# A change to a kernel

A Trainium2 kernel in raw Bass. Each change is traced through the code before it is run; then its result is given, and at the end why.

## The inputs

From the reference program:

~~~python
D_MODEL = 1024
BATCH = 1
SEQ = 1024
DEPTH = 1
DEC_BATCH = 8
DEC_SEQ = 1
PAST_LEN = 4096
PAGE_SIZE = 128
MLA_HEADS = 8
Q_LORA = 384
KV_LORA = 256
QK_NOPE = 64
QK_ROPE = 32
V_HEAD = 64
Q_BLOCK = 128
RET_HEADS = 4
RET_DK = 128
RET_DV = 256
RET_CHUNK = 128
PEER_HEADS = 8
N_KEYS = 128
N_EXPERTS = N_KEYS * N_KEYS
PEER_DQ = 256
PEER_TOPK = 16
PEER_BLOCK = 128
ROPE_BASE = 10000.0
EPS = 1e-6
IN_WIDTH = Q_LORA + KV_LORA + QK_ROPE + 2 * RET_HEADS * RET_DK + 2 * RET_HEADS * RET_DV + 2 * D_MODEL
kernel_name = 'hybrid_mla_retention_peer_step'
_drawn_inputs = setup_inputs
def setup_inputs(seed: int = 0) -> dict:
    key = jax.random.key(seed)
    ks = jax.random.split(key, 24)
    f32 = jnp.float32
    n_pages = PAST_LEN // PAGE_SIZE
    n_phys = (DEC_BATCH * n_pages * 5) // 4
    def nrm(k, shape, scale):
        return jax.random.normal(k, shape, f32) * scale
    def gain(k, shape):
        return 1.0 + 0.02 * jax.random.normal(k, shape, f32)
    page_table = jax.random.permutation(ks[5], n_phys)[: DEC_BATCH * n_pages].reshape(DEC_BATCH, n_pages).astype(jnp.int32)
    return {
        'x_prompt': nrm(ks[0], (BATCH, SEQ, D_MODEL), 1.0),
        'x_sample': nrm(ks[1], (DEC_BATCH, DEC_SEQ, D_MODEL), 1.0),
        'cache_ckv': nrm(ks[2], (DEPTH, n_phys, PAGE_SIZE, KV_LORA), 1.0),
        'cache_krope': nrm(ks[3], (DEPTH, n_phys, PAGE_SIZE, QK_ROPE), 1.0),
        'state_ret': nrm(ks[4], (DEPTH, DEC_BATCH, RET_HEADS, RET_DK, RET_DV), RET_DK ** -0.5),
        'page_table': page_table,
        'attn_norm_g': gain(ks[6], (DEPTH, D_MODEL)),
        'w_in': nrm(ks[7], (DEPTH, D_MODEL, IN_WIDTH), D_MODEL ** -0.5),
        'q_norm_g': gain(ks[8], (DEPTH, Q_LORA)),
        'w_uq': nrm(ks[9], (DEPTH, Q_LORA, MLA_HEADS * (QK_NOPE + QK_ROPE)), Q_LORA ** -0.5),
        'kv_norm_g': gain(ks[10], (DEPTH, KV_LORA)),
        'w_uk': nrm(ks[11], (DEPTH, KV_LORA, MLA_HEADS, QK_NOPE), KV_LORA ** -0.5),
        'w_uv': nrm(ks[12], (DEPTH, KV_LORA, MLA_HEADS, V_HEAD), KV_LORA ** -0.5),
        'ret_norm_g': gain(ks[13], (DEPTH, RET_HEADS * RET_DV)),
        'w_oa': nrm(ks[14], (DEPTH, MLA_HEADS * V_HEAD, D_MODEL), (MLA_HEADS * V_HEAD) ** -0.5),
        'w_ob': nrm(ks[15], (DEPTH, RET_HEADS * RET_DV, D_MODEL), (RET_HEADS * RET_DV) ** -0.5),
        'w_out': nrm(ks[16], (DEPTH, D_MODEL, D_MODEL), D_MODEL ** -0.5),
        'ffn_norm_g': gain(ks[17], (DEPTH, D_MODEL)),
        'peer_w_q': nrm(ks[18], (DEPTH, D_MODEL, PEER_HEADS * PEER_DQ), D_MODEL ** -0.5),
        'peer_sub_keys': nrm(ks[19], (DEPTH, 2, PEER_HEADS, N_KEYS, PEER_DQ // 2), (PEER_DQ // 2) ** -0.5),
        'peer_u': nrm(ks[20], (DEPTH, N_EXPERTS, D_MODEL), D_MODEL ** -0.5),
        'peer_v': nrm(ks[21], (DEPTH, N_EXPERTS, D_MODEL), PEER_HEADS ** -0.5),
        'final_norm_g': gain(ks[22], (D_MODEL,)),
    }
def setup_inputs(seed=0):
    import zlib
    import numpy as np
    out = dict(_drawn_inputs(seed))
    spreads = {}
    factors = {'cache_krope': 2.79,
     'q_norm_g': 8.0,
     'kv_norm_g': 2.738,
     'ret_norm_g': 10.425,
     'final_norm_g': 7.679,
     'ffn_norm_g': 4.343}
    for name, (base, spread) in spreads.items():
        noise = np.random.default_rng([zlib.crc32(name.encode()), seed]).standard_normal(out[name].shape)
        drawn = base * np.exp(spread * noise) if base else spread * noise
        out[name] = __import__('jax').numpy.asarray(drawn.astype(out[name].dtype))
    for name, factor in factors.items():
        out[name] = (out[name] * factor).astype(out[name].dtype)
    return out
~~~

## The kernel

This version passes the check below. Parts that the changes do not touch are left out, as marked.

~~~python
from contextlib import ExitStack
import numpy as np
import concourse.bass as bass
from concourse import mybir
ALU = mybir.AluOpType
ACT = mybir.ActivationFunctionType
F32 = mybir.dt.float32
I32 = mybir.dt.int32
U32 = mybir.dt.uint32
AX = mybir.AxisListType.X
ds = bass.ds
P = 128
EPS = 1e-6
ROPE_BASE = 10000.0
TOPK = 16
NEG = -1e30
# ... lines 17 to 21 left out
        self.sem, self.per = sem, per
    def wait(self, eng, t, k=None):
        value = t * self.per + (self.per if k is None else k)
        if isinstance(value, int) and value <= 0:
            return
        eng.wait_ge(self.sem, value)
class Link:
    def __init__(self, sem):
        self.sem, self.k = sem, 0
# ... lines 31 to 34 left out
    def mark(self, ins):
        ins.then_inc(self.sem, 1)
        self.k += 1
    def join(self, eng):
        eng.wait_ge(self.sem, self.k)
class Jobs:
    def __init__(self, filled, drained, order, banks, blocks, before=None):
        self.filled, self.drained, self.banks, self.before, self.blocks = filled, drained, banks, before, blocks
# ... lines 43 to 47 left out
    def bank(self, t, name, i=0):
        return self.banks[(self.at[t, name] + i) % len(self.banks)]
    def may_fill(self, pe, t, name, i=0):
        j = self.at[t, name] + i
        if self.before is not None and j < len(self.banks):
            pe.wait_ge(self.before.drained, self.before.total)
        if j >= len(self.banks):
            pe.wait_ge(self.drained, j + 1 - len(self.banks))
    def wait_filled(self, eng, t, name, i=0):
        assert name not in self.blocks
        eng.wait_ge(self.filled, self.fills[t, name] + i + 1)
    def wait_drained(self, eng, t, name, i=0):
        if t >= 0:
            eng.wait_ge(self.drained, self.at[t, name] + i + 1)
def program(nc, a, out, const):
    _, SEQ, D = a["x_prompt"].shape
    NB = a["x_sample"].shape[0]
    _, NPHYS, PAGE, KVL = a["cache_ckv"].shape
    ROPE = a["cache_krope"].shape[3]
    _, _, RH, RDK, RDV = a["state_ret"].shape
    NPAGES = a["page_table"].shape[1]
    QL = a["q_norm_g"].shape[1]
    NH = a["w_uk"].shape[2]
    NOPE = a["w_uk"].shape[3]
    VH = a["w_uv"].shape[3]
    _, _, PH, NK, PD = a["peer_sub_keys"].shape
    assert PAGE == P and NK == P and PD == P and RDK == P and D == 1024 and NB == 8
    HD = NOPE + ROPE
    T = SEQ // P
    KC = D // P
    QC = QL // P
    SCALE = float(HD) ** -0.5
# ... lines 80 to 104 left out
    for t, part in order:
# ... lines 106 to 111 left out
    with ExitStack() as ctx:
        def sb(name, words, dt=F32):
            return ctx.enter_context(nc.sbuf_tensor(name, [P, words], dt))
        def sem(name):
            return ctx.enter_context(nc.semaphore(name))
        def signal(name, per=1):
            return Signal(sem(name), per)
        def grid(ap, n):
            return ap.rearrange("p (a b) -> p a b", a=n)
        ident = sb("ident", P)
# ... lines 122 to 127 left out
        decay_t = sb("decay_t", RH * P)
        q_decay = sb("q_decay", RH * P)
# ... lines 130 to 138 left out
        KV = sb("KV", max(NH * SEQ, NPAGES * KVL) + max(T * NH * VH, NPAGES * ROPE + 3072))
        VAT = max(NH * SEQ, NPAGES * KVL)
# ... lines 141 to 155 left out
        WK = sb("WK", max(4 * D, NPAGES * P) + 8)
        sc = [WK[:, 0:D], WK[:, 3 * D:4 * D]]
        pt = WK[:, D:2 * D]
        maskb = WK[:, 2 * D:3 * D]
        xn2 = maskb
        xload = WK[:, 3 * D:4 * D]
        oa = WK[:, 3 * D:4 * D]
        rqk = WK[:, 3 * D:4 * D]
        rqt, rqd, rkt, kd = (WK[:, i * 512:(i + 1) * 512] for i in range(4))
        at = WK[:, 3 * D:3 * D + 512]
        wide = sb("wide", 2 * D)
        t2, oret = wide[:, 0:D], wide[:, D:2 * D]
        qb = sb("qb", NH * HD)
# ... lines 169 to 172 left out
        stat = sb("stat", 16)
        nr = sb("nr", 48)
        mx, nmx, sums = sb("mx", NH), sb("nmx", NH), sb("sums", NH)
# ... lines 176 to 185 left out
        i0, i1 = sb("i0", P), sb("i1", P)
        gs = sb("gs", 2 * PH)
        cuts = [0]
        def cut(words):
            cuts.append(cuts[-1] + words)
# ... lines 191 to 208 stand in the diff
        p_sel = decay_t[:, 2 * P:2 * P + NB + TOPK]
        p_tmp = decay_t[:, 3 * P:4 * P]
        p_idf, p_wt, p_dots, p_ga, p_gb, p_coef = (q_decay[:, i * PH:(i + 1) * PH] for i in range(6))
        p_selc = q_decay[:, P:P + PH * NB]
        p_id = pe_id[T % 2][:, 0:PH]
        p_x = t2
        p_u = [rows[:, i * D:(i + 1) * D] for i in range(4)] + [WK[:, i * D:(i + 1) * D] for i in range(4)]
        p_v = [KV[:, i * D:(i + 1) * D] for i in range(7)] + [xt[:, :]]
        PS = ctx.enter_context(nc.psum_tensor("PS", [P, 8 * 512], F32))
        bank = [PS[:, i * 512:(i + 1) * 512] for i in range(8)]
# ... lines 219 to 237 left out
        A = Jobs(sem("act_filled"), sem("act_drained"), a_order, bank[0:3], blocks)
        DJ = Jobs(sem("dve_filled"), sem("dve_drained"),
                 [(t, n, c) for t in range(T) for n, c in (("retA", 1), ("stateU", 1), ("score", NH), ("out", 2), ("pscore", 2))],
                 [PS[:, 4 * 512:6 * 512]], blocks)
        KJ = Jobs(sem("keys_filled"), sem("keys_drained"), [(0, "keys", 4)], bank[0:4], blocks)
        s_names = [("xT", 2), ("linA", NA), ("qlT", 1), ("ckT", 1), ("rqT", 1), ("uq", NU), ("qnT", 1), ("qrT", 1),
                   ("ukT", 4), ("qabs", 1), ("rg", 2), ("bT", 2), ("ob", 2), ("ovT", 1), ("oa", 2), ("gate", 4),
                   ("mT", 2), ("x2T", 2), ("wq", 4), ("pqT", 4)]
        AS = Jobs(sem("s_act_filled"), sem("s_act_drained"), [(0, n, c) for n, c in s_names], bank[0:2], blocks, A)
        DS = Jobs(sem("s_dve_filled"), sem("s_dve_drained"), [(0, "out", 2), (0, "pscore", 2)], [PS[:, 4 * 512:6 * 512]],
# ... lines 248 to 280 left out
        NPAIR = PH * TOPK
        on_pe = []
        for n in range(T * NPAIR):
            turn = (n + LAG) % NPAIR // 2
            busy = n + LAG < (T - 1) * NPAIR and any(a <= turn < b for a, b in VECTOR_TURNS)
# ... lines 286 to 293 left out
        turn_of = {turn: i for i, turn in enumerate(turns)}
# ... lines 295 to 320 left out
        s_state_new = signal("s_state_new")
        s_state_stored = [sem(f"s_state_stored{i}") for i in range(3)]
        s_masked = signal("s_masked", 2)
        s_outer = signal("s_outer")
        s_oret = signal("s_oret")
        s_zero = sem("s_zero")
# ... lines 327 to 338 stand in the diff
        s_rowm = signal("s_rowm")
        s_diff = signal("s_diff")
# ... lines 341 to 348 stand in the diff
        s_pv_new = signal("s_pv_new")
        s_osc = signal("s_osc")
        s_ot_filled = signal("s_ot_filled")
        s_ota = signal("s_ota")
        s_ov_filled = sem("s_ov_filled")
# ... lines 354 to 408 left out
                sp_blocks(sp, t + 1, "linA")
        def sp_store_y(sp, t, n=P):
            y_ready.wait(sp, t)
            dst = (out["y_p"][0][ds(t * P, P), :] if n == P else out["y_s"].rearrange("b s d -> (b s) d"))
            sp.dma_start(dst, xr[t % 2][0:n, :]).then_inc(y_stored, 16)
# ... lines 414 to 419 stand in the diff
        def s_state_buf(b):
            at_ = VAT + NPAGES * ROPE + b % 3 * RH * RDV
            return KV[:, at_:at_ + RH * RDV]
        def sp_sample(sp):
# ... lines 424 to 427 left out
            def load_pages(g):
                _, numbers = nc.values_load_multi_w_load_instructions(
                    pages_reg[0:1, 4 * g:4 * g + 4], engines=[mybir.EngineType.SP], min_val=0, max_val=NPHYS - 1)
                if g >= PAGE_SLOTS:
                    sp.wait_ge(s_pv.sem, g - PAGE_SLOTS + 1)
                for k, page in enumerate(numbers):
                    sp.dma_start(page_at(g)[:, k * KVL:(k + 1) * KVL],
                                 a["cache_ckv"][0][ds(page, 1)].rearrange("o p c -> (o p) c")).then_inc(s_pages[g % PAGE_SLOTS], 16)
                    sp.dma_start(krope_at(g)[:, k * ROPE:(k + 1) * ROPE],
                                 a["cache_krope"][0][ds(page, 1)].rearrange("o p c -> (o p) c")).then_inc(s_pages[g % PAGE_SLOTS], 16)
            for b in range(2):
                load_state(b)
            for b in range(NB):
                if b + 2 < NB:
                    s_oret.wait(sp, b - 1)
                    if b >= 1:
                        sp.wait_ge(s_state_stored[(b + 2) % 3], 16 * ((b + 2) // 3))
                    load_state(b + 2)
                for c in range(NCH):
                    if c * NB // NCH == b:
                        load_pages(c)
                s_state_new.wait(sp, b)
                sp.dma_start(out["ret_s"][0][b:b + 1].rearrange("o h d e -> d (o h) e"),
                             s_state_buf(b).rearrange("p (h e) -> p h e", h=RH)).then_inc(s_state_stored[b % 3], 16)
# ... lines 452 to 456 left out
            for i in range(3):
                sp.wait_ge(s_state_stored[i], 16 * len(range(i, NB, 3)))
            for g in range(NCH, NB * NCH):
                load_pages(g)
            sp.wait_ge(s_pv.sem, NB * NCH - 4)
        @block.sync
        def _(sp):
            n = 0
            for dst, src in ((ident[:, :], const["ident"]), (decay_t[:, :], const["decay"]), (q_decay[:, :], const["q_decay"]),
# ... lines 466 to 498 left out
            for i in range(3):
                sp.wait_ge(s_state_stored[i], 16 * len(range(i, NB, 3)))
# ... lines 501 to 638 left out
                        last = nc.tensor.matmul(DD.bank(tj, "score", h)[:, i:i + w], qt[0:HD, h * P:(h + 1) * P],
                                                key_t[0:HD, h, i:i + w], start=True, stop=True)
# ... lines 641 to 712 left out
        def pe_sample(pe):
            q_roped.wait(pe, T)
            AS.may_fill(pe, 0, "qnT")
            for h in range(NH):
                last = nc.tensor.transpose(AS.bank(0, "qnT")[0:NOPE, h * NB:(h + 1) * NB], qb[0:NB, h * HD:h * HD + NOPE],
                                           ident[0:NB, 0:NB])
            last.then_inc(AS.filled, 1)
            AS.may_fill(pe, 0, "qrT")
            for h in range(NH):
                nc.tensor.transpose(AS.bank(0, "qrT")[0:ROPE, h * NB:(h + 1) * NB], qb[0:NB, h * HD + NOPE:(h + 1) * HD],
                                    ident[0:NB, 0:NB])
            krope_ready.wait(pe, T)
            nc.tensor.transpose(AS.bank(0, "qrT")[0:ROPE, NH * NB:(NH + 1) * NB], knat[0:NB, NOPE:HD],
                                ident[0:NB, 0:NB]).then_inc(AS.filled, 1)
            pe.wait_ge(DJ.drained, DJ.total)
            heads_normed.wait(pe, T - 1)
            def outer(b):
                s_masked.wait(pe, b, 1)
                for h in range(RH):
                    last = nc.tensor.matmul(PS[:, 4 * 512 + h * RDV:4 * 512 + (h + 1) * RDV], kmb[b % 2][0:NB, h * P:(h + 1) * P],
# ... lines 733 to 746 left out
            for i in range(4):
                AS.may_fill(pe, 0, "ukT", i)
                for k in range(4):
                    g = 4 * i + k
                    last = nc.tensor.transpose(AS.bank(0, "ukT", i)[0:NOPE, k * P:(k + 1) * P],
                                               uk[:, (g % 2) * 512 + (g // 2) * NOPE:(g % 2) * 512 + (g // 2 + 1) * NOPE], ident[:, :])
                last.then_inc(AS.filled, 1)
            AS.wait_drained(pe, 0, "ukT", 3)
            AS.may_fill(pe, 0, "qabs")
            for g in range(2 * NH):
                last = nc.tensor.matmul(AS.bank(0, "qabs")[:, ((g % 2) * NH + g // 2) * NB:((g % 2) * NH + g // 2 + 1) * NB],
                                        ukt[0:NOPE, g * P:(g + 1) * P],
                                        psq[0:NOPE, (g // 2) * NB:(g // 2 + 1) * NB], start=True, stop=True)
            last.then_inc(AS.filled, 1)
# ... lines 761 to 780 stand in the diff
                        bank[6][0:1, 420:420 + NH],
                        t2[:, (3 + part) * P + b:(3 + part) * P + b + 1] if part < 2 else nkr[0:ROPE, b:b + 1],
# ... lines 783 to 828 stand in the diff
                                                stop=(c == NCH - 1 and j > 0))
                    last.then_inc(s_pv.sem, 1)
                if b == 0:
# ... lines 832 to 846 stand in the diff
                    last = nc.tensor.matmul(bank[6][0:NB, h * VH:(h + 1) * VH], ota[:, (c * NH + h) * NB:(c * NH + h + 1) * NB],
                                            uv[:, c * 512 + h * VH:c * 512 + (h + 1) * VH], start=(c == 0), stop=(c == 1))
            last.then_inc(s_ov_filled, 1)
        ukt = WK[:, 0:2 * NH * P]
        psq = rt
# ... lines 852 to 868 left out
        def _(pe):
            pe.wait_ge(const_in, 16 * CONST_LOADS)
            pe.wait_ge(setup_in, 16)
            for i in range(4):
                transposes(KJ, 0, pe, "keys", i, [rows[:, (4 * i + k) * P:(4 * i + k + 1) * P] for k in range(4)])
            pe.wait_ge(KJ.drained, 4)
# ... lines 875 to 884 left out
            nc.tensor.transpose(bank[3][:, 0:NB], p_owner, ident[0:NB, 0:NB])
            nc.tensor.transpose(bank[3][:, NB:NB + TOPK], p_rank, ident[0:TOPK, 0:TOPK])
# ... lines 887 to 899 left out
        def act_block(act, J, t, tj, name, i, emit):
# ... lines 901 to 903 left out
            emit(J.bank(tj, name, i)).then_inc(J.drained, 1)
            yield name
        def act_drain(act, J, tj, name, i, emit):
            J.wait_filled(act, tj, name, i)
            emit(J.bank(tj, name, i)).then_inc(J.drained, 1)
        copy = nc.scalar.copy
        def act_copy(dst, scale=1.0):
            return lambda b: nc.scalar.activation(dst, b, ACT.Copy, scale=scale)
        def act_gained(act, J, tj, name, i, dst, gain, count=4):
            J.wait_filled(act, tj, name, i)
            b = J.bank(tj, name, i)
            for k in range(count):
                g = count * i + k
                last = nc.scalar.activation(dst[:, g * P:(g + 1) * P], b[:, k * P:(k + 1) * P], ACT.Copy,
                                            scale=gain[:, g:g + 1])
            last.then_inc(J.drained, 1)
# ... lines 920 to 935 left out
        def act_front(act, t, sample=False):
# ... lines 937 to 941 left out
            act_drain(act, J, tj, "ckT", 0, lambda b: nc.scalar.activation(t2[:, 3 * P:5 * P], b[:, 0:2 * P], ACT.Copy))
            act_drain(act, J, tj, "rqT", 0, lambda b: nc.scalar.activation(rqt, b, ACT.Copy))
            if not sample:
                act_drain(act, J, tj, "rkT", 0, lambda b: nc.scalar.activation(rkt, b, ACT.Copy, scale=float(RDK) ** -0.5))
                act_drain(act, J, tj, "knat", 0, lambda b: nc.scalar.activation(
                    knat[:, :].rearrange("p (h d) -> p h d", h=NH)[:, :, 0:NOPE], b.rearrange("p (h d) -> p h d", h=NH), ACT.Copy))
                act_drain(act, J, tj, "value", 0, lambda b: nc.scalar.activation(
# ... lines 949 to 957 left out
            else:
                for i in range(2):
# ... lines 960 to 964 left out
                    last.then_inc(J.drained, 1)
                yield "reto"
            ret_negmean.wait(act, t)
            for h in range(RH):
                last = nc.scalar.activation(junk[:, h * RDV:(h + 1) * RDV],
                                            oret[:, h * RDV:(h + 1) * RDV], ACT.Square,
                                            bias=rstat[:, RH + h:RH + h + 1], accum_out=rstat[:, 2 * RH + h:2 * RH + h + 1])
# ... lines 972 to 974 left out
            for h in range(RH):
                nc.scalar.activation(oret[:, h * RDV:(h + 1) * RDV], oret[:, h * RDV:(h + 1) * RDV], ACT.Identity,
                                     bias=rstat[:, RH + h:RH + h + 1],
                                     scale=rstat[:, 3 * RH + h:3 * RH + h + 1]).then_inc(ret_normed.sem, 1)
# ... lines 979 to 982 left out
            else:
                for i in range(2):
                    act_drain(act, J, tj, "keyT", i, lambda b: nc.scalar.activation(
                        KV[0:HD, 0:NH * SEQ].rearrange("p (h s) -> p h s", h=NH)[:, 4 * i:4 * i + 4, ds(t * P, P)],
                        b[0:HD, :].rearrange("p (h s) -> p h s", h=4), ACT.Copy))
                for i in range(2):
                    act_drain(act, J, tj, "qT", i, lambda b: nc.scalar.activation(qt[0:HD, 4 * i * P:4 * (i + 1) * P], b[0:HD, :], ACT.Copy))
                yield "keys"
                groups = prob_groups(t)
                for h in range(NH):
# ... lines 993 to 996 left out
                    for i in range(groups):
                        w = min(512, (t + 1) * P - i * 512)
                        act_drain(act, J, tj, "probT", groups * h + i,
                                  lambda b: nc.scalar.activation(pt[:, i * 512:i * 512 + w], b[:, 0:w], ACT.Copy))
                    yield "head"
            for i in range(2):
# ... lines 1003 to 1008 left out
                nc.scalar.activation(WK[:, D + i * BW:D + (i + 1) * BW], b[:, 0:BW], ACT.Copy).then_inc(J.drained, 1)
# ... lines 1010 to 1015 left out
            act_drain(act, J, tj, "ovT", 0, lambda b: nc.scalar.activation(t2[:, 0:512], b, ACT.Copy))
# ... lines 1017 to 1019 left out
            for i in range(4):
                yield from act_block(act, J, t, tj, "gate", i,
                                     lambda b: nc.scalar.activation(WK[:, i * BW:(i + 1) * BW], b[:, 0:BW], ACT.Tanh, scale=0.5))
            for i in range(2):
                act_drain(act, J, tj, "mT", i, lambda b: nc.scalar.activation(t2[:, 4 * i * P:4 * (i + 1) * P], b, ACT.Copy, scale=0.5))
# ... lines 1025 to 1027 left out
            for i in range(2):
                act_drain(act, J, tj, "x2T", i, lambda b: nc.scalar.activation(xt[:, 4 * i * P:4 * (i + 1) * P], b, ACT.Copy))
            yield "x2"
            for i in range(4):
# ... lines 1032 to 1039 left out
                nc.scalar.activation(z[:, i * BW:(i + 1) * BW], b[:, 0:BW], ACT.Copy).then_inc(J.drained, 1)
                yield "wq"
            for i in range(4):
                act_drain(act, J, tj, "pqT", i, lambda b: nc.scalar.activation(WK[:, 4 * i * P:4 * (i + 1) * P], b, ACT.Copy))
# ... lines 1044 to 1049 left out
            for i, at_ in enumerate(LIN_A_YIELDS if sample else act_linA(act, t + 1)):
                if i == 11:
                    top_shifted.wait(act, t)
                    nc.scalar.activation(gw[:, :], gw[:, :], ACT.Exp).then_inc(top_exp.sem, 1)
                yield at_
            yield "end"
        junk = WK[:, 3 * D:4 * D]
        def act_sample(act):
            act_drain(act, AS, 0, "qnT", 0, lambda b: nc.scalar.activation(psq[0:NOPE, 0:NH * NB], b[0:NOPE, 0:NH * NB], ACT.Copy))
            AS.wait_filled(act, 0, "qrT")
            nc.scalar.activation(nkr[0:ROPE, :], AS.bank(0, "qrT")[0:ROPE, NH * NB:(NH + 1) * NB], ACT.Copy)
            for j in range(4):
                last = nc.scalar.activation(qr4[32 * j:32 * (j + 1), :], AS.bank(0, "qrT")[0:ROPE, 0:NH * NB], ACT.Copy)
            last.then_inc(AS.drained, 1)
            for b in range(NB):
                yield "ret"
            s_masked.wait(act, NB - 1)
# ... lines 1067 to 1073 stand in the diff
                last = nc.scalar.activation(oret[0:NB, h * RDV:(h + 1) * RDV],
                                            bank[6 if h < 2 else 2][0:NB, (h % 2) * RDV:(h % 2 + 1) * RDV], ACT.Copy,
                                            accum_out=rstat[0:NB, h:h + 1])
            last.then_inc(s_ret_sum, 1)
# ... lines 1078 to 1128 stand in the diff
            link(dve, V.tensor_scalar(y.bitcast(I32), x.bitcast(I32), -0.5, RSQRT_MAGIC, ALU.mult, ALU.add))
            for _ in range(3):
                link(dve, V.scalar_tensor_tensor(out=u, in0=y, scalar=-0.5, in1=y, op0=ALU.mult, op1=ALU.mult))
                link(dve, V.tensor_tensor(u, u, x, ALU.mult))
                link(dve, V.scalar_tensor_tensor(out=y, in0=u, scalar=1.5, in1=y, op0=ALU.add, op1=ALU.mult))
            return y
        def spread(ap, n, width):
            return ap.unsqueeze(2).broadcast_to([P, n, width])
        def over(ap, n, width):
            return ap.unsqueeze(1).broadcast_to([P, n, width])
        def rotate(dve, link, src, dst, tmp_a, tmp_b, n, half, cos, nsin, sin):
            a4 = tmp_a.rearrange("p (n c d) -> p n c d", n=n, c=2)
            b4 = tmp_b.rearrange("p (n c d) -> p n c d", n=n, c=2)
            link.mark(V.tensor_tensor(a4[:, :, 0, :], src[:, :, 0:half], over(cos, n, half), ALU.mult))
            link.mark(V.tensor_tensor(a4[:, :, 1, :], src[:, :, half:2 * half], over(cos, n, half), ALU.mult))
            link.mark(V.tensor_tensor(b4[:, :, 0, :], src[:, :, half:2 * half], over(nsin, n, half), ALU.mult))
# ... lines 1145 to 1149 left out
        def top16(dve, link, src, n, width, vals, idx):
            def every(f):
                for g in range(n):
                    link.mark(f(g, src[:, g * width:(g + 1) * width], slice(g * TOPK, g * TOPK + 8), slice(g * TOPK + 8, (g + 1) * TOPK)))
                link.join(dve)
# ... lines 1155 to 1164 left out
        def dve_x_norm(dve, t):
            link = fd
            x_in.wait(dve, t)
            link(dve, V.tensor_tensor_reduce(out=WK[:, 0:D], in0=xload, in1=xload, scale=1.0, scalar=0.0, op0=ALU.mult,
                                             op1=ALU.add, accum_out=stat[:, 0:1]))
            link(dve, V.tensor_scalar(stat[:, 0:1], stat[:, 0:1], 1.0 / D, EPS, ALU.mult, ALU.add))
            r = rsqrt(dve, link, stat[:, 0:1], 1, nr)
            V.tensor_scalar(xload, xload, r, None, ALU.mult).then_inc(x_normed.sem, 1)
        def dve_front(dve, t, sample=False):
# ... lines 1174 to 1216 left out
            else:
                J.wait_drained(dve, tj, "rqT")
                V.tensor_tensor(rqd, rqt, q_decay[:, :], ALU.mult).then_inc(q_decayed.sem, 1)
                DD.wait_filled(dve, tj, "retA")
                k_decayed.wait(dve, t)
                V.tensor_tensor(at, DD.bank(tj, "retA")[:, 0:512], decay_t[:, :], ALU.mult).then_inc(DD.drained, 1)
# ... lines 1223 to 1225 left out
                for h in range(RH):
                    hs = slice(h * RDV, (h + 1) * RDV)
                    ins = V.scalar_tensor_tensor(out=state[:, hs], in0=state[:, hs], scalar=const["chunk_decay"][h],
# ... lines 1229 to 1231 left out
                ins.then_inc(DD.drained, 1)
# ... lines 1233 to 1245 left out
            if not sample:
                for h in range(NH):
                    DD.wait_filled(dve, tj, "score", h)
# ... lines 1249 to 1254 left out
                    V.tensor_tensor_reduce(out=sc[h % 2][:, 0:w], in0=DD.bank(tj, "score", h)[:, 0:w], in1=maskb[:, 0:w],
                                           scale=1.0, scalar=NEG * 2, op0=ALU.add, op1=ALU.max,
                                           accum_out=mx[:, h:h + 1]).then_inc(DD.drained, 1)
                    DD.wait_drained(dve, tj, "score", h)
                    V.tensor_scalar(nmx[:, h:h + 1], mx[:, h:h + 1], -SCALE, None, ALU.mult).then_inc(max_ready.sem, 1)
# ... lines 1260 to 1281 left out
            for i in range(2):
# ... lines 1283 to 1285 left out
                V.tensor_tensor(xin[:, i * 512:(i + 1) * 512], DD.bank(tj, "out", i)[:, 0:512], xin[:, i * 512:(i + 1) * 512],
                                ALU.add).then_inc(DD.drained, 1)
# ... lines 1288 to 1305 left out
            for i in range(2):
                DD.wait_filled(dve, tj, "pscore", i)
                V.tensor_tensor(wide[:, i * D:(i + 1) * D].rearrange("p (g k) -> p g k", g=PH),
                                DD.bank(tj, "pscore", i).rearrange("p (g k) -> p g k", g=PH),
                                spread(r[:, i:2 * PH:2], PH, P), ALU.mult).then_inc(DD.drained, 1)
# ... lines 1311 to 1320 left out
            for a0, na, nb, at_ in CORNER:
                link.mark(V.tensor_tensor(cand.rearrange("p (h c) -> p h c", h=PH)[:, :, at_:at_ + na * nb].rearrange("p h (a b) -> p h a b", a=na),
                                          sv0[:, :, a0:a0 + na].unsqueeze(3).broadcast_to([P, PH, na, nb]),
                                          sv1[:, :, 0:nb].unsqueeze(2).broadcast_to([P, PH, na, nb]), ALU.add))
            link.join(dve)
# ... lines 1326 to 1329 left out
            V.tensor_tensor(gw[:, :].rearrange("p (h k) -> p h k", h=PH), ts_[:, :].rearrange("p (h k) -> p h k", h=PH),
                            ts_[:, :].rearrange("p (h k) -> p h k", h=PH)[:, :, 0:1].broadcast_to([P, PH, TOPK]),
# ... lines 1332 to 1334 left out
            oh = WK[:, 0:P * TOPK]
            oh4 = oh.rearrange("p (h k a) -> p h k a", h=PH, k=TOPK)
            top_shifted.wait(dve, t)
            link.mark(V.tensor_copy(dif3[:, :, 0:1], sif3[0][:, :, 0:1]))
            link.mark(V.tensor_tensor(dif3[:, :, 1:TOPK], sif3[0][:, :, 1:TOPK], sif3[0][:, :, 0:TOPK - 1], ALU.subtract))
            link(dve, V.tensor_copy(tf[:, :], tp[:, :]))
            for which, (op, edges, table, dst) in enumerate(((ALU.is_ge, starts16, dif3, i0), (ALU.is_equal, iota16, sif3[1], i1))):
                if which == 1:
                    link.mark(V.tensor_scalar(i1[:, :], tf[:, :], float(CORNER[1][3]), 2.0, ALU.is_ge, ALU.mult))
# ... lines 1344 to 1352 left out
                link(dve, V.tensor_tensor(oh4, oh4, table.unsqueeze(2).broadcast_to([P, PH, TOPK, TOPK]), ALU.mult))
                link(dve, V.tensor_reduce(dst[:, :], oh.rearrange("p (s a) -> p s a", s=P), AX, ALU.add))
                yield "linA"
            link(dve, V.scalar_tensor_tensor(out=i0[:, :], in0=i0[:, :], scalar=float(NK), in1=i1[:, :], op0=ALU.mult, op1=ALU.add))
            link.mark(V.tensor_copy(eid[:, :], i0[:, :]))
            top_exp.wait(dve, t)
            link(dve, V.tensor_reduce(gs[:, 0:PH], gw[:, :].rearrange("p (h k) -> p h k", h=PH), AX, ALU.add))
# ... lines 1360 to 1363 left out
            yield "end"
        def A_job_read(dve, t, h):
            A.wait_filled(dve, t, "probT", prob_groups(t) * (h + 1) - 1)
        def dve_sample_ret(dve):
            AS.wait_drained(dve, 0, "rqT")
# ... lines 1369 to 1378 stand in the diff
            def mask(b):
                s_outer.wait(dve, b - 2)
                V.tensor_scalar(kmb[b % 2][0:NB, :], rqk[0:NB, RH * P:2 * RH * P], ret_eye[0:NB, b:b + 1], None,
                                ALU.mult).then_inc(s_masked.sem, 1)
                s_oret.wait(dve, b - 2)
                V.tensor_tensor(qmb[b % 2].rearrange("p (h b) -> p h b", h=RH),
                                rqt.rearrange("p (h c) -> p h c", h=RH)[:, :, 0:NB],
                                diag8[:, b * NB:(b + 1) * NB].unsqueeze(1).broadcast_to([P, RH, NB]), ALU.mult).then_inc(s_masked.sem, 1)
            mask(0)
            for b in range(NB):
# ... lines 1389 to 1392 left out
                for h in range(RH):
                    hs = slice(h * RDV, (h + 1) * RDV)
                    last = V.scalar_tensor_tensor(out=s_state_buf(b)[:, hs], in0=s_state_buf(b)[:, hs], scalar=const["gamma"][h],
                                                  in1=PS[:, 4 * 512 + h * RDV:4 * 512 + (h + 1) * RDV], op0=ALU.mult, op1=ALU.add)
                last.then_inc(s_state_new.sem, 1)
# ... lines 1398 to 1419 stand in the diff
                                snew.unsqueeze(1).broadcast_to([1, 4, 32]), ALU.max).then_inc(s_rowm.sem, 1)
                s_rowm.wait(dve, b)
                s_exp.wait(dve, b - 1)
# ... lines 1423 to 1434 stand in the diff
            V.tensor_copy(qb[0:NB, 0:NH * VH], bank[6][0:NB, :]).then_inc(heads_normed.sem, 1)
        def dve_experts(dve):
            link = pdl
            for step in range(STEPS):
                if step < T * NPAIR:
                    g, k = divmod(step, TOPK)
                    wait_row(dve, "u", step)
                    row, at_ = row_slot("u", step), g % 2 * TOPK + k
                    V.tensor_tensor_reduce(out=row, in0=row, in1=px[:, :], scale=1.0, scalar=0.0, op0=ALU.mult,
                                           op1=ALU.add, accum_out=dots[:, at_:at_ + 1]).then_inc(u_used.sem, 1)
# ... lines 1445 to 1489 left out
        def dve_experts_sample(dve):
            link = pdl
            y = xr[T % 2]
            V.tensor_copy(p_owner.rearrange("p (b k) -> p b k", b=NB),
                          ident[0:NB, 0:NB].unsqueeze(2).broadcast_to([NB, NB, TOPK])).then_inc(p_built, 1)
            V.tensor_copy(p_rank.rearrange("p (b k) -> p b k", b=NB),
                          ident[0:TOPK, 0:TOPK].unsqueeze(1).broadcast_to([TOPK, NB, TOPK])).then_inc(p_built, 1)
# ... lines 1497 to 1538 left out
        def act_experts(act):
            for step in range(STEPS):
                if step % TOPK == 0 and TOPK <= step <= T * NPAIR:
                    g = step // TOPK - 1
                    gelu_in.wait(act, 0, g + 1)
                    nc.scalar.activation(gb_[:, :], ga_[:, :], ACT.Tanh, scale=GELU_C).then_inc(gelu_tanh.sem, 1)
# ... lines 1545 to 1555 left out
        def _(act):
            act.wait_ge(const_in, 16 * CONST_LOADS)
            for i in range(4):
                KJ.wait_filled(act, 0, "keys", i)
                nc.scalar.activation(keys_t[:, 4 * i * P:4 * (i + 1) * P], KJ.bank(0, "keys", i), ACT.Copy).then_inc(KJ.drained, 1)
# ... lines 1561 to 1568 left out
            nc.scalar.activation(p_x[:, :], PS[:, 6 * 512:8 * 512], ACT.Copy).then_inc(p_rows_out, 1)
            act.wait_ge(p_gelu_in, 1)
            nc.scalar.activation(p_gb, p_ga, ACT.Tanh, scale=GELU_C).then_inc(p_tanh, 1)
# ... lines 1572 to 1596 left out
PAGE_SLOTS = 12
# ... lines 1598 to 1602 left out
LAG = 20
# ... lines 1604 to 1606 left out
def _constants(seq, past, rope, rdk, rh, nb):
# ... lines 1608 to 1618 left out
    q_decay = np.broadcast_to(np.exp((i[None, :] + 1.0) * lg[:, None])[None], (P, rh, P))
# ... lines 1620 to 1631 left out
def kernel(**inputs):
# ... lines 1633 to 1644 left out
    _, _, page, kvl = inputs["cache_ckv"].shape
# ... lines 1646 to 1655 left out
    out = {n: nc.dram_tensor(f"out_{n}_dram", s, _mybir.dt.from_np(_np.dtype("float32")), kind="ExternalOutput").ap()
           for n, s in outs.items()}
# ... lines 1658 to 1660 left out
~~~

## The check

Each version is built for the chip and then run in the instruction-level simulator with its race detector on. The run must end, and the outputs must be finite and agree with the reference within bounds. A version can fail by a data race, a semaphore race, a deadlock, NaN or inf, wrong values, a read of memory that it has not written, or a refusal by the build. The simulator fills memory that was never written with NaN and refuses most reads of bytes that still belong to an earlier tile.

## Change 1, to the kernel above

~~~diff
--- before.py
+++ after.py
@@ -191,18 +191,17 @@
             assert cuts[-1] <= NH * P
             return qt[:, cuts[-2]:cuts[-1]]
         qabs = cut(2 * NH * NB)
-        qr4 = cut(NH * NB)
+        qrep = qb[:, 0:9 * NH * NB]
+        qr4 = qrep[:, 8 * NH * NB:9 * NH * NB]
         nkr = cut(NB)
         qmb = [cut(RH * NB) for _ in range(2)]
         ota = cut(2 * NH * NB)
         o_sc = cut(KVL)
-        qsc = cut(2 * 32)
-        qsr = cut(P)
+        qsc = [decay_t[:, 0:9 * 32], q_decay[:, 0:9 * 32]]
         sel4 = cut(P)
         kmb = [WK[:, 512 * (i + 1):512 * (i + 2)] for i in range(2)]
         rowm, snew, drow = (rt[0:1, NH * NB + 32 * i:NH * NB + 32 * (i + 1)] for i in range(3))
         rowm4, pnew4 = (rt[0:1, NH * NB + 96 + P * i:NH * NB + 96 + P * (i + 1)] for i in range(2))
-        blockmask = stat[:, 8:12]
         flat = WK[0:1, 2 * D:4 * D]
         p_owner = decay_t[0:NB, 0:P]
         p_rank = decay_t[0:TOPK, P:2 * P]
@@ -327,12 +326,11 @@
         s_ret_sum = sem("s_ret_sum")
         s_setup = sem("s_setup")
         s_flat = sem("s_flat")
-        s_staged = signal("s_staged", 2)
+        s_staged = signal("s_staged")
         NCH = NPAGES // 4
         s_pages = [sem(f"s_pages{i}") for i in range(PAGE_SLOTS)]
         s_new_filled = signal("s_new_filled")
-        s_kt_filled = signal("s_kt_filled", 3 * NCH)
-        s_kt_drained = signal("s_kt_drained", 3 * NCH)
+        s_turned = signal("s_turned", NCH)
         s_sc_filled = signal("s_sc_filled", NCH)
         s_max = signal("s_max")
         s_mrow = signal("s_mrow")
@@ -341,8 +339,7 @@
         s_mcol = signal("s_mcol")
         s_nm = signal("s_nm")
         s_exp = signal("s_exp", 2)
-        s_pt_filled = signal("s_pt_filled", 2)
-        s_pt_drained = signal("s_pt_drained", 2)
+        s_pt = signal("s_pt")
         s_l_filled = signal("s_l_filled")
         s_weight = signal("s_weight")
         s_pv = signal("s_pv", NCH)
@@ -414,6 +411,9 @@
         def page_at(g):
             i = g % PAGE_SLOTS
             return KV[:, i * 4 * KVL:(i + 1) * 4 * KVL] if i < NCH else wbuf[:, (i - NCH) * 4 * KVL:(i - NCH + 1) * 4 * KVL]
+        turned = [KV[:, VAT + PAGE_SLOTS * P + i * 1152:VAT + PAGE_SLOTS * P + (i + 1) * 1152] for i in range(2)]
+        def scores_at(b):
+            return 4 * 512 if b % 2 == 0 else 0
         def krope_at(g):
             i = g % PAGE_SLOTS
             return KV[:, VAT + i * 4 * ROPE:VAT + (i + 1) * 4 * ROPE]
@@ -761,20 +761,22 @@
             AS.wait_drained(pe, 0, "qabs")
             pe.wait_ge(s_ret_sum, 1)
         def pe_sample_attention(pe):
-            ktb = [KV[:, VAT + PAGE_SLOTS * P + i * 1152:VAT + PAGE_SLOTS * P + (i + 1) * 1152] for i in range(2)]
-            pe.wait_ge(s_setup, 1)
-            def turn(b, c):
-                g = b * NCH + c
-                pe.wait_ge(s_pages[g % PAGE_SLOTS], 8 * 16 * (g // PAGE_SLOTS + 1))
-                for part in range(2):
-                    s_kt_drained.wait(pe, b, 3 * c + part - 2)
-                    for k in range(4):
-                        last = nc.tensor.transpose(bank[part][:, k * P:(k + 1) * P],
-                                                   page_at(g)[:, k * KVL + part * P:k * KVL + (part + 1) * P], ident[:, :])
-                    last.then_inc(s_kt_filled.sem, 1)
-                s_kt_drained.wait(pe, b, 3 * c)
-                nc.tensor.transpose(bank[2][:, 0:P], krope_at(g), ident[:, :]).then_inc(s_kt_filled.sem, 1)
-            def attend(b):
+            def score(b, c):
+                s_turned.wait(pe, b, c + 1)
+                if c == 0:
+                    s_staged.wait(pe, b)
+                    s_exp.wait(pe, b - 2)
+                blocks_of = turned[c % 2][:, 0:4 * KVL].rearrange("p (j k m) -> p k j m", j=4, m=32)
+                at_ = scores_at(b) + c * P
+                for k in range(9):
+                    for q in range(4):
+                        quarter = slice(32 * q, 32 * (q + 1))
+                        last = nc.tensor.matmul(
+                            PS[quarter, at_:at_ + P], qsc[b % 2][quarter, k * 32:(k + 1) * 32],
+                            blocks_of[quarter, k] if k < 8 else turned[c % 2][quarter, 4 * KVL:4 * KVL + P],
+                            start=(k == 0), stop=(k == 8))
+                last.then_inc(s_sc_filled.sem, 1)
+            def new_key(b):
                 s_ota.wait(pe, b - 1)
                 for part in range(3):
                     last = nc.tensor.matmul(
@@ -783,46 +785,20 @@
                         qabs[:, part * NH * NB + b:(part + 1) * NH * NB:NB] if part < 2 else qr4[0:ROPE, b:NH * NB:NB],
                         start=(part == 0), stop=(part == 2))
                 last.then_inc(s_new_filled.sem, 1)
-                def score(c):
-                    s_kt_drained.wait(pe, b, 3 * c + 3)
-                    if c == 0:
-                        s_staged.wait(pe, b)
-                        s_pt_drained.wait(pe, b - 1)
-                    for part in range(3):
-                        for j in range(4):
-                            last = nc.tensor.matmul(
-                                PS[32 * j:32 * (j + 1), 4 * 512 + c * P:4 * 512 + (c + 1) * P],
-                                qsc[:, part * 32:(part + 1) * 32] if part < 2 else qsr[:, 32 * j:32 * (j + 1)],
-                                ktb[c % 2][:, part * 512 + j * P:part * 512 + (j + 1) * P] if part < 2 else ktb[c % 2][:, 1024:1024 + P],
-                                start=(part == 0), stop=(part == 2))
-                    last.then_inc(s_sc_filled.sem, 1)
-                for c in range(NCH):
-                    if 1 < c + 1 < NCH:
-                        turn(b, c + 1)
-                    score(c)
-                    if c < NCH - 2:
-                        yield "page"
+            def maxima(b):
                 s_max.wait(pe, b)
                 nc.tensor.transpose(bank[6][0:1, 256:256 + P], mx[:, 0:1], ident[:, :]).then_inc(s_mrow.sem, 1)
-                if b + 1 < NB:
-                    turn(b + 1, 0)
+            def max_column(b):
                 s_rowm.wait(pe, b)
                 nc.tensor.matmul(bank[6][:, 384:385], rowm4, ident[0:1, 0:1], start=True, stop=True).then_inc(s_mcol.sem, 1)
-                yield "page"
+            def totals(b):
                 s_exp.wait(pe, b)
-                for i in range(NCH):
-                    last = nc.tensor.transpose(bank[4 + i // 4][:, i % 4 * P:(i % 4 + 1) * P], WK[:, i * P:(i + 1) * P], ident[:, :])
-                    if i % 4 == 3:
-                        last.then_inc(s_pt_filled.sem, 1)
                 nc.tensor.matmul(bank[6][:, 392:393], sel4, sums[:, 0:1], start=True, stop=False)
                 nc.tensor.matmul(bank[6][:, 392:393], pnew4, ident[0:1, 0:1], start=False, stop=True).then_inc(s_l_filled.sem, 1)
-                yield "page"
-                if b + 1 < NB:
-                    turn(b + 1, 1)
+            def values(b):
                 s_weight.wait(pe, b)
+                s_pt.wait(pe, b)
                 for c in range(NCH):
-                    if c % 4 == 0:
-                        s_pt_drained.wait(pe, b, c // 4 + 1)
                     for j in range(4):
                         last = nc.tensor.matmul(bank[6][32 * j:32 * (j + 1), 0:KVL], WK[:, D + c * P + 32 * j:D + c * P + 32 * (j + 1)],
                                                 page_at(b * NCH + c)[:, j * KVL:(j + 1) * KVL], start=(c == 0),
@@ -832,15 +808,23 @@
                     pe.wait_ge(s_flat, 16)
                 nc.tensor.matmul(bank[6][0:32, 0:KVL], pnew4[:, 0:32], flat[:, b * KVL:(b + 1) * KVL], start=False,
                                  stop=True).then_inc(s_pv_new.sem, 1)
+            def outputs(b):
                 s_osc.wait(pe, b)
                 for c in range(2):
                     last = nc.tensor.matmul(bank[6][:, 400 + c * NH:400 + (c + 1) * NH], o_sc[:, c * P:(c + 1) * P], sel4[:, 0:NH],
                                             start=True, stop=True)
                 last.then_inc(s_ot_filled.sem, 1)
-            turn(0, 0)
-            turn(0, 1)
+            pe.wait_ge(s_setup, 1)
             for b in range(NB):
-                yield from attend(b)
+                for c in range(NCH):
+                    if c == NCH - 2:
+                        new_key(b)
+                    score(b, c)
+                    if b > 0 and c < 5:
+                        (maxima, max_column, totals, values, outputs)[c](b - 1)
+                    yield "page"
+            for stage in (maxima, max_column, totals, values, outputs):
+                stage(NB - 1)
             s_ota.wait(pe, NB - 1)
             for h in range(NH):
                 for c in range(2):
@@ -1067,7 +1051,14 @@
             s_outer.wait(act, NB - 1)
             for i in range(4):
                 act_drain(act, AS, 0, "ukT", i, lambda b: nc.scalar.activation(ukt[0:NOPE, 4 * i * P:4 * (i + 1) * P], b[0:NOPE, :], ACT.Copy))
-            act_drain(act, AS, 0, "qabs", 0, lambda b: nc.scalar.activation(qabs[:, :], b[:, 0:2 * NH * NB], ACT.Copy))
+            AS.wait_filled(act, 0, "qabs")
+            nc.scalar.activation(qabs[:, :], AS.bank(0, "qabs")[:, 0:2 * NH * NB], ACT.Copy)
+            for q in range(4):
+                for i in range(4):
+                    last = nc.scalar.activation(
+                        qrep[32 * q:32 * (q + 1), 0:8 * NH * NB].rearrange("p (c k n) -> p c k n", c=2, k=4)[:, :, i],
+                        AS.bank(0, "qabs")[32 * i:32 * (i + 1), 0:2 * NH * NB].rearrange("p (c n) -> p c n", c=2), ACT.Copy)
+            last.then_inc(AS.drained, 1)
             s_oret.wait(act, NB - 1)
             act.wait_ge(s_zero, 2)
             for h in range(RH):
@@ -1078,51 +1069,38 @@
         def act_sample_attention(act):
             AS.wait_drained(act, 0, "qabs")
             act.wait_ge(s_setup, 1)
-            ktb = [KV[:, VAT + PAGE_SLOTS * P + i * 1152:VAT + PAGE_SLOTS * P + (i + 1) * 1152] for i in range(2)]
             for i in range(3):
                 act.wait_ge(s_state_stored[i], 16 * len(range(i, NB, 3)))
-            def keys(b, c):
-                for part in range(3):
-                    w = 512 if part < 2 else P
-                    s_kt_filled.wait(act, b, 3 * c + part + 1)
-                    s_sc_filled.wait(act, b, c - 1)
-                    nc.scalar.activation(ktb[c % 2][:, part * 512:part * 512 + w], bank[part][:, 0:w],
-                                         ACT.Copy).then_inc(s_kt_drained.sem, 1)
-            def attend(b):
-                s_sc_filled.wait(act, b, 0)
-                nc.scalar.activation(qsc.rearrange("p (c m) -> p c m", c=2)[:, :, 0:NH],
-                                     qabs.rearrange("p (c h b) -> p c h b", c=2, h=NH)[:, :, :, b], ACT.Copy).then_inc(s_staged.sem, 1)
-                for c in range(NCH):
-                    if 1 < c + 1 < NCH:
-                        keys(b, c + 1)
-                    if c < NCH - 2:
-                        yield "page"
-                yield "page"
+            def stage_queries(b):
+                s_sc_filled.wait(act, b - 2)
+                nc.scalar.activation(qsc[b % 2].rearrange("p (k m) -> p k m", k=9)[:, :, 0:NH],
+                                     qrep.rearrange("p (k h b) -> p k h b", k=9, h=NH)[:, :, :, b], ACT.Copy).then_inc(s_staged.sem, 1)
+            def exponents(b):
                 s_nm.wait(act, b)
-                nc.scalar.activation(WK[:, 0:D], PS[:, 4 * 512:6 * 512], ACT.Exp, bias=nmx[:, 0:1], scale=SCALE,
+                s_pt.wait(act, b - 1)
+                nc.scalar.activation(WK[:, 0:D], PS[:, scores_at(b):scores_at(b) + 2 * 512], ACT.Exp, bias=nmx[:, 0:1], scale=SCALE,
                                      accum_out=sums[:, 0:1]).then_inc(s_exp.sem, 1)
                 s_diff.wait(act, b)
                 nc.scalar.activation(pnew4.rearrange("p (j m) -> p j m", j=4), drow.unsqueeze(1).broadcast_to([1, 4, 32]), ACT.Exp,
                                      scale=SCALE).then_inc(s_exp.sem, 1)
-                if b + 1 < NB:
-                    keys(b + 1, 0)
-                yield "page"
-                for i in range(2):
-                    s_pt_filled.wait(act, b, i + 1)
-                    s_pv.wait(act, b - 1)
-                    nc.scalar.activation(WK[:, D + i * 512:D + (i + 1) * 512], bank[4 + i], ACT.Copy).then_inc(s_pt_drained.sem, 1)
-                if b + 1 < NB:
-                    keys(b + 1, 1)
+            def scaled(b):
                 s_pv_new.wait(act, b)
                 s_weight.wait(act, b)
                 nc.scalar.activation(o_sc, bank[6][:, 0:KVL], ACT.Copy, scale=sums[:, 1:2]).then_inc(s_osc.sem, 1)
+            def turned_out(b):
                 s_ot_filled.wait(act, b)
                 nc.scalar.activation(ota.rearrange("p (c b) -> p c b", b=NB)[:, :, b], bank[6][:, 400:400 + 2 * NH],
                                      ACT.Copy).then_inc(s_ota.sem, 1)
-            keys(0, 0)
-            keys(0, 1)
+            stage_queries(0)
             for b in range(NB):
-                yield from attend(b)
+                for c in range(NCH):
+                    if b > 0 and c in (1, 3, 4):
+                        {1: exponents, 3: scaled, 4: turned_out}[c](b - 1)
+                    if c == NCH - 1 and b + 1 < NB:
+                        stage_queries(b + 1)
+                    yield "page"
+            for stage in (exponents, scaled, turned_out):
+                stage(NB - 1)
         V = nc.vector
         def rsqrt(dve, link, x, n, tmp):
             y, u = tmp[:, 0:n], tmp[:, n:2 * n]
@@ -1369,10 +1347,9 @@
             AS.wait_drained(dve, 0, "qrT")
             dve.wait_ge(s_zero, 2)
             link = fd
-            link.mark(V.memset(qsc, 0.0))
-            link.mark(V.memset(qsr, 0.0))
+            for i in range(2):
+                link.mark(V.memset(qsc[i], 0.0))
             link.mark(V.memset(snew, 0.0))
-            link.mark(V.tensor_reduce(blockmask, ident[:, :].rearrange("p (j m) -> p j m", j=4), AX, ALU.add))
             link(dve, V.tensor_reduce(sel4[:, 0:32], ident[:, :].rearrange("p (j m) -> p m j", j=4), AX, ALU.add))
             V.tensor_copy(sel4[:, 32:P].rearrange("p (j m) -> p j m", j=3),
                           sel4[:, 0:32].unsqueeze(1).broadcast_to([P, 3, 32])).then_inc(s_setup, 1)
@@ -1398,22 +1375,22 @@
                 yield "ret"
         def dve_sample(dve):
             link = fd
-            def one(b):
-                s_sc_filled.wait(dve, b, 0)
-                V.tensor_tensor(qsr.rearrange("p (j m) -> p j m", j=4)[:, :, 0:NH],
-                                qr4.rearrange("p (h b) -> p h b", h=NH)[:, :, b].unsqueeze(1).broadcast_to([P, 4, NH]),
-                                blockmask.unsqueeze(2).broadcast_to([P, 4, NH]), ALU.mult).then_inc(s_staged.sem, 1)
-                s_new_filled.wait(dve, b)
-                s_diff.wait(dve, b - 1)
-                link.mark(V.tensor_copy(snew[:, 0:NH], bank[6][0:1, 420:420 + NH]))
-                for c in range(NCH - 2):
-                    if c == 4:
-                        s_sc_filled.wait(dve, b, 4)
-                        link.mark(V.tensor_reduce(nr[:, 0:1], bank[4], AX, ALU.max))
-                    yield "page"
-                s_sc_filled.wait(dve, b)
-                link(dve, V.tensor_reduce(nr[:, 1:2], bank[5], AX, ALU.max))
+            def turn(g):
+                if g >= NB * NCH:
+                    return
+                dve.wait_ge(s_pages[g % PAGE_SLOTS], 8 * 16 * (g // PAGE_SLOTS + 1))
+                s_sc_filled.wait(dve, 0, g - 1)
+                V.transpose(turned[g % 2][:, 0:4 * KVL], page_at(g))
+                V.transpose(turned[g % 2][:, 4 * KVL:4 * KVL + P], krope_at(g)).then_inc(s_turned.sem, 1)
+            def half_max(b, i):
+                s_sc_filled.wait(dve, b, 4 * (i + 1))
+                at_ = scores_at(b) + i * 512
+                link.mark(V.tensor_reduce(nr[:, i:i + 1], PS[:, at_:at_ + 512], AX, ALU.max))
+            def maxima(b):
+                half_max(b, 1)
+                link.join(dve)
                 V.tensor_tensor(mx[:, 0:1], nr[:, 0:1], nr[:, 1:2], ALU.max).then_inc(s_max.sem, 1)
+            def row_maxima(b):
                 s_mrow.wait(dve, b)
                 link(dve, V.tensor_reduce(rowm, bank[6][0:1, 256:256 + P].rearrange("p (j m) -> p m j", j=4), AX, ALU.max))
                 V.tensor_tensor(rowm4.rearrange("p (j m) -> p j m", j=4), rowm.unsqueeze(1).broadcast_to([1, 4, 32]),
@@ -1423,12 +1400,28 @@
                 V.tensor_tensor(drow, snew, rowm4[:, 0:32], ALU.subtract).then_inc(s_diff.sem, 1)
                 s_mcol.wait(dve, b)
                 V.tensor_scalar(nmx[:, 0:1], bank[6][:, 384:385], -SCALE, None, ALU.mult).then_inc(s_nm.sem, 1)
-                yield "page"
-                yield "page"
+            def weights(b):
+                s_exp.wait(dve, b, 1)
+                s_pv.wait(dve, b - 1)
+                V.transpose(WK[:, D:2 * D], WK[:, 0:D]).then_inc(s_pt.sem, 1)
                 s_l_filled.wait(dve, b)
                 V.reciprocal(sums[:, 1:2], bank[6][:, 392:393]).then_inc(s_weight.sem, 1)
+            turn(0)
+            turn(1)
             for b in range(NB):
-                yield from one(b)
+                for c in range(NCH):
+                    if b > 0 and c < 3:
+                        (maxima, row_maxima, weights)[c](b - 1)
+                    if c == 4:
+                        half_max(b, 0)
+                    if c == NCH - 1:
+                        s_new_filled.wait(dve, b)
+                        s_diff.wait(dve, b - 1)
+                        link.mark(V.tensor_copy(snew[:, 0:NH], bank[6][0:1, 420:420 + NH]))
+                    turn(b * NCH + c + 2)
+                    yield "page"
+            for stage in (maxima, row_maxima, weights):
+                stage(NB - 1)
             dve.wait_ge(s_ov_filled, 1)
             V.memset(qb[:, :], 0.0).then_inc(s_zero, 1)
             dve.wait_ge(s_zero, 3)
~~~

### Trace

1. The hunks in order.
- Buffers: `qrep = qb[:, 0:576]`, with `qr4` now its columns 512:576; `qsc` becomes two 288-column views of `decay_t` and `q_decay`; `qsr` and `blockmask` go.
- Semaphores: `s_staged` per 1; `s_kt_filled` and `s_kt_drained` replaced by `s_turned` (per NCH = 32/4 = 8); the `s_pt_filled`/`s_pt_drained` pair replaced by `s_pt`.
- `turned[0..1]` take the old `ktb` region of KV; `scores_at(b)` gives PS column 2048 (banks 4, 5) for even b and 0 (banks 0, 1) for odd b.
- PE: `turn` is removed. `score(b, c)` issues 36 matmuls with K = 32, M = 32, N = 128. The probability transposes go, and stages are pipelined one b late.
- ACT: 16 extra copies from the "qabs" bank into `qrep`; `keys` goes; `stage_queries`, `exponents`, `scaled`, `turned_out` are added.
- DVE: memsets of `qsc[i]`; `V.transpose` of pages into `turned` and of `WK[:, 0:D]` into `WK[:, D:2 * D]`; new loop order.

2. Layout of `score`. The Trainium skill, "VectorE: DVE Perf Modes", says the DVE transpose works on independent 32×32 blocks. So `turned[32q+a, 32B+m] = page[32q+m, 32B+a]` with B = 8j + k. The rearrange `"p (j k m) -> p k j m"` gives k = 8, and `blocks_of[quarter, k]` is [32 channels, 4 pages, 32 tokens]. `qrep[32q+a, (c, i, n)]` holds channel 128c + 32i + a, so k = 4c + i matches. Rope: `krope_at(g)` has 4 blocks of 32, one per page, and `qr4` is replicated over four quadrants as block k = 8. The score at partition 32q+h, column c·128+32j+m, belongs to page j, token 32q+m. After the block transpose of the exponentials, `WK[32q+m, D + cP + 32j + h]` is the weight of token 32q+m of page j, which is what `values` contracts against `page_at(...)[:, j * KVL:...]`. The arithmetic agrees.

3. Row tiles in `score`. Trip b = 0, c = 0: `at_` = 2048, bank 4, columns 0:128. For k = 0, q = 0..3, lhsT and rhs start at partitions 0, 32, 64, 96, and the outputs start at the same partitions. These are four different row tiles, issued back to back on PE with no wait, all into bank 4. Can they collide? The Trainium skill, "PSUM — Partial Sum Buffer", quotes the vendor guide: different row tiles cannot access the same PSUM bank at the same time, and software must synchronise them. The same page records the measured error for one bank × quadrant, and says accesses in different quadrants of one bank by two engines ran clean. Here each row tile keeps its own quadrant, so the measured case is not exactly this one, but the quoted rule is by bank and no line orders the four. The removed code used full-height operands, one row tile, with column tiles only. This stays open as a possible bank conflict on every trip. The `start=(k == 0)` flag clears only bank × own quadrant, and earlier c groups there are finished, so the accumulation itself is sound.

4. `s_turned` and `turned`. DVE `turn(g)` waits `s_sc_filled >= g - 1`, so score g−2, the last reader of `turned[g % 2]`, is complete. PE `score` waits `s_turned >= 8b + c + 1`. NCH is even, so `c % 2` equals `g % 2`. For g = 63 the waits are 62 and 64, both reachable.

5. `turned` against the state buffers. `turned` covers VAT+1536 to VAT+3840. `s_state_buf` covers VAT+1024 to VAT+4096, and these overlap. In the passing code ACT wrote this region, after `act.wait_ge(s_state_stored[i], 16 * len(range(i, NB, 3)))`. The writer is now DVE. `turn(0)` waits on `s_pages[0] >= 128` and on `s_sc_filled` at value −1, which returns at once. `turn(1)` waits on `s_pages[1]` and value 0, which is also skipped. Does `s_pages` imply the stores are done? SP issues `load_pages(0)` in trip b = 0, long before the store of state 7, so it does not.

6. Which store is exposed. State 7 sits in buffer 7 % 3 = 1, VAT+2048 to VAT+3072. State 6 sits in buffer 0, VAT+1024 to VAT+2048. `turned[0]` is VAT+1536 to VAT+2688 and touches both. SP reads buffer 1 by DMA after `s_state_new.wait(sp, 7)`, and completion shows on `s_state_stored[1]`. No printed DVE line waits on `s_state_stored`. A chain through ACT does not help: `turn(0)` waits on nothing that ACT increments after its own waits. The DVE transpose write and the `ret_s` store read are unordered on the printed lines. The DVE lines between `dve_sample_ret` and `dve_sample` are left out.

7. Bank 6 under the new pipeline. `new_key(b)` waits `s_ota` of b−1, which follows `scaled`, `s_weight` and `s_nm`, so earlier reads are done. The `snew` copy at c = 7 waits `s_new_filled`. PE `maxima(b)` waits `s_max`, raised after `link.join(dve)`, which covers that copy. `max_column` waits `s_rowm`, `totals` waits `s_exp` (after `s_nm`), `values` waits `s_weight`, and `outputs` waits `s_osc`. Each pair is closed by one of these waits.

8. Score banks. For even b, `half_max(b, 0)` reads bank 4 after 4 scores while PE writes bank 5; for odd b these are banks 0 and 1. Reuse at b+2 waits `s_exp` of b, which follows `s_nm`, `s_max` and both maxima. `exponents` waits `s_pt` of b−1 before overwriting `WK[:, 0:D]`, and `weights` waits `s_pv` of b−1 before overwriting its target. These hold.

9. Deadlock. PE order for b = 1: score(1,0), maxima(0), score(1,1), max_column(0). DVE at c = 0 does maxima(0), then turn(10), which needs score count 9, already issued. At c = 1 row_maxima needs `s_mcol`, which follows score(1,1), and turned 9 was made earlier. At c = 2 `weights(0)` needs `s_l_filled`, after score(1,2), and turn(10) is done. At c = 7 `new_key` was issued at c = 6. Page 12 needs `s_pv >= 1`, given by `values(0)` at c = 3 after score 11; turn(12) runs at DVE c = 2 after `weights(0)`, so there is no cycle.

10. `qrep` over `qb`. The `qr4` write into `qb[:, 512:576]` follows the "qrT" fill, and matmuls complete in program order, so PE's reads of `qb` are over. `qsc` padding is zeroed before `s_setup`. Whether the last readers of `decay_t` and `q_decay` precede the memsets lies in lines left out.

11. Weighing. The layouts and the counts hold. Two kinds of unordered accesses remain: the DVE transposes into `turned[0]` and `turned[1]` against the state stores, met first at `turn(0)`, and the four row tiles sharing one bank in `score`, met just after. Both are data races, and the first rests on a wait that stayed on ACT when the write moved to DVE. The forecast is a data race.

Verdict before the run: it fails with a data race (chance of passing: 14 in 100).

### Result

The version failed with a data race.

~~~text
RaceCondition: Single-core race (core 0)
WRITE(KV) without proper synchronization with prior op READ(KV) that updates s_state_stored0 to 48, but this WRITE only waited on s_state_stored0 >= 32. The prior op is SDMA packets on HWDGE queue of SP (qSPDynamicHW) engines 0,1,2,3,4,5,6,7,8,9,10,11,12,13,14,15 (#869 on engine 0).
Prior Instruction I-2189 :  SP DMACopy wait:S[s_state_new]>=7 out=[dt.float32@out_ret_s_dram_set+786432:[[256, 128], [32768, 4], [1, 256]]] in=[dt.float32@KV_set+9216:[[12288, 128], [256, 4], [1, 256]]] queue=qSPDynamicHW mode=Copy oob_is_err=True cce_op=AluOpType.bypass single_packet=False ant_dge_precooked=True  update:S[s_state_stored0]+=16
Current Instruction I-36888 : DVE StreamTranspose wait:S[s_pages0]>=128 out=[dt.float32@KV_set+9728:[[12288, 128], [1, 1024]]] in=[dt.float32@KV_set:[[12288, 128], [1, 1024]]] 
~~~

## Trying a fix

Step 6 found it: the prior READ is the store of state 6 at KV column 9216 = VAT+1024, raising `s_state_stored0` to 48; the current WRITE is `turn(0)`, transposing into `turned[0]` at 9728 = VAT+1536. DVE needs the full store counts before `turn(0)` and `turn(1)`.

~~~diff
--- before.py
+++ after.py
@@ -1407,4 +1407,6 @@
                 s_l_filled.wait(dve, b)
                 V.reciprocal(sums[:, 1:2], bank[6][:, 392:393]).then_inc(s_weight.sem, 1)
+            for i in range(3):
+                dve.wait_ge(s_state_stored[i], 16 * len(range(i, NB, 3)))
             turn(0)
             turn(1)
~~~

The waits demand 48, 48 and 32, the totals of the eight stores, so both `turned` buffers are free before their first write. The stores need only `s_state_new`, which DVE has raised by then, so no printed cycle arises. The open risk is what the first fault hid: four row tiles sharing a bank in `score`, in different quadrants, and expert work interleaved with the new stage order. A pass is more likely than not. Chance of passing: 73 in 100.

The patched version passed the check.

The run confirms that the three waits are enough for the check; the patched version was not run on a chip. They cure the fault: `turned` reaches into all three state buffers, and the first transposes can no longer overlap the stores. The forecast's "The stores need only `s_state_new`" is false: SP's earlier `s_oret` and `s_state_stored` waits precede them too. The order in which DVE runs `dve_sample_ret` and `dve_sample`, and the body of `load_state`, stand in left-out lines; the run ended, so no cycle arose. ACT's copy of the wait guards no printed KV write any more.

## Why change 1 failed

The rule that decides the case: an engine's write into a DMA's source must be ordered after the DMA's read, as by the DMA's full completion count, waited for directly or through a chain of waits; the Trainium skill, "DMA: Bandwidth & Descriptors", says that only the full count means that all data has landed. Before the change ACT wrote this region in `keys`, behind its own `act.wait_ge(s_state_stored[i], ...)`; the change gave the write to DVE and left that wait on ACT. A chip would be harmed when a store is late: transposed page data would reach `ret_s` (not run).

The trace in hindsight. Step 5 decided it. Step 6 followed the store of state 7; the message names state 6, whose overlap that step listed. Step 6 flagged left-out DVE lines; the message shows that whatever order they give stops one store short on `s_state_stored0`.

Step 11 is false for the check in "Both are data races": only the first was reported. The patched version keeps the four row tiles of step 3 and raises nothing. That settles the check only; the PSUM page's row-tile rule stays open on a chip (not run).

Step 10 left open whether the last readers of `decay_t` and `q_decay` precede the memsets; the patched version keeps those memsets and passes.

To carry over. When a write into a reused region moves to another engine, list the waits that the old writer held for that region, DMA store completions included, and check that the new writer is ordered behind the same counts, by its own waits or through a chain of them.
